# A change to a kernel

A Trainium2 kernel in Tile for eight cores. Each change is traced through the code before it is run; then its result is given, and at the end why.

## The inputs

From the reference program:

~~~python
D_MODEL = 1024
BATCH = 1
SEQ = 512
DEPTH = 1
N_HEADS = 8
HEAD_DIM = 128
GDN_WIDTH = N_HEADS * HEAD_DIM
SC_WIDTH = D_MODEL
CONV_W = 3
CHUNK = 64
D_FF = 4 * D_MODEL
LN_EPS = 1e-5
RMS_EPS = 1e-6
L2_EPS = 1e-6
DEEPNORM_ALPHA = (2 * DEPTH) ** 0.25
DEEPNORM_BETA = (8 * DEPTH) ** -0.25
IN_SPLITS = (3 * GDN_WIDTH,
             GDN_WIDTH,
             2 * N_HEADS,
             2 * N_HEADS,
             SC_WIDTH,
             SC_WIDTH,
             SC_WIDTH,
             D_MODEL,
             D_MODEL)
IN_COLS = sum(IN_SPLITS)
kernel_name = 'hybrid_gdn_shortconv_deepnorm_encoder'
_drawn_inputs = setup_float32
def setup_float32(seed: int = 0) -> dict:
    key = jax.random.key(0)
    ks = jax.random.split(key, 20)
    f32 = jnp.float32
    nrm = lambda k, shape, s: jax.random.normal(k, shape, f32) * s
    x = jax.random.normal(ks[0], (BATCH, SEQ, D_MODEL), f32)
    w_in = nrm(ks[1], (DEPTH, D_MODEL, IN_COLS), D_MODEL ** -0.5)
    conv_qkv = nrm(ks[2], (DEPTH, CONV_W, 3 * GDN_WIDTH), CONV_W ** -0.5)
    a_log = jnp.log(jax.random.uniform(ks[3], (DEPTH, 2, N_HEADS), f32, 1.0, 16.0))
    dt = jnp.exp(jax.random.uniform(ks[4], (DEPTH, 2, N_HEADS), f32,
                                    math_log(1e-3), math_log(1e-1)))
    dt_bias = dt + jnp.log(-jnp.expm1(-dt))
    gdn_norm_w = 1.0 + nrm(ks[5], (DEPTH, HEAD_DIM), 0.02)
    w_o_gdn = nrm(ks[6], (DEPTH, GDN_WIDTH, D_MODEL), GDN_WIDTH ** -0.5)
    conv_sc = nrm(ks[7], (DEPTH, CONV_W, SC_WIDTH), CONV_W ** -0.5)
    w_o_sc = nrm(ks[8], (DEPTH, SC_WIDTH, D_MODEL), SC_WIDTH ** -0.5)
    w_out = nrm(ks[9], (DEPTH, D_MODEL, D_MODEL), DEEPNORM_BETA * D_MODEL ** -0.5)
    ln1_g = 1.0 + nrm(ks[10], (DEPTH, D_MODEL), 0.02)
    ln1_b = nrm(ks[11], (DEPTH, D_MODEL), 0.02)
    w_up = nrm(ks[12], (DEPTH, D_MODEL, D_FF), D_MODEL ** -0.5)
    b_up = nrm(ks[13], (DEPTH, D_FF), 0.02)
    w_down = nrm(ks[14], (DEPTH, D_FF, D_MODEL), DEEPNORM_BETA * D_FF ** -0.5)
    b_down = nrm(ks[15], (DEPTH, D_MODEL), 0.02)
    ln2_g = 1.0 + nrm(ks[16], (DEPTH, D_MODEL), 0.02)
    ln2_b = nrm(ks[17], (DEPTH, D_MODEL), 0.02)
    return {'x': x, 'w_in': w_in, 'conv_qkv': conv_qkv, 'a_log': a_log, 'dt_bias': dt_bias,
            'gdn_norm_w': gdn_norm_w, 'w_o_gdn': w_o_gdn, 'conv_sc': conv_sc, 'w_o_sc': w_o_sc,
            'w_out': w_out, 'ln1_g': ln1_g, 'ln1_b': ln1_b, 'w_up': w_up, 'b_up': b_up,
            'w_down': w_down, 'b_down': b_down, 'ln2_g': ln2_g, 'ln2_b': ln2_b}
def setup_float32(seed=0):
    import zlib
    import numpy as np
    out = dict(_drawn_inputs(seed))
    spreads = {}
    factors = {'gdn_norm_w': 22.599,
     'ln1_g': 2.792,
     'ln1_b': 2.751,
     'b_up': 4.773,
     'b_down': 18.726,
     'ln2_g': 8.122,
     'ln2_b': 8.191}
    for name, (base, spread) in spreads.items():
        noise = np.random.default_rng([zlib.crc32(name.encode()), seed]).standard_normal(out[name].shape)
        drawn = base * np.exp(spread * noise) if base else spread * noise
        out[name] = jnp.asarray(drawn.astype(out[name].dtype))
    for name, factor in factors.items():
        out[name] = (out[name] * factor).astype(out[name].dtype)
    return out
def setup_inputs():
    return {k: jnp.asarray(v).astype(jnp.bfloat16) for k, v in setup_float32(0).items()}
~~~

## The kernel

This version passes the check below. Parts that the changes do not touch are left out, as marked.

~~~python
import numpy as np
import ml_dtypes
import concourse.bass as bass
from concourse import mybir
BF = mybir.dt.bfloat16
F32 = mybir.dt.float32
AF = mybir.ActivationFunctionType
OP = mybir.AluOpType
ALPHA = 2.0 ** 0.25
GROUPS = [list(range(8))]
AXES = ("core_a", "core_b", "hbm")
LEVELS = (2, 4, 8, 16, 32, 64)
def input_shard_spec():
    return {
        "w_up": (None, None, AXES),
        "b_up": (None, AXES),
        "w_down": (None, AXES, None),
    }
def _const_table():
    idx = np.arange(128)
    eye = np.eye(128)
    cols = []
    for d in range(2):
        bad = idx[None, :] < idx[:, None] if d == 0 else idx[None, :] > idx[:, None]
        cols.append(np.where(bad, -1e30, 0.0))
    for d in range(2):
# ... lines 27 to 33 stand in the diff
            f = low if d == 0 else ~low
# ... lines 35 to 40 stand in the diff
    V, S, G, PE = nc.vector, nc.scalar, nc.gpsimd, nc.tensor
    pid = nc.sync.partition_id()
    vpid = nc.vector.partition_id()
    tab = nc.inline_tensor(_const_table(), name="tab")
    x = ins["x"][0]
    w_in = ins["w_in"][0]
    out = outs[0][0]
    import contextlib
    with contextlib.ExitStack() as st:
        sb = st.enter_context(tc.sbuf_pool(name="sb", bufs=1))
        ps = st.enter_context(tc.psum_pool(name="ps", bufs=1))
        def T(shape, dt=BF, name=None, tag=None, bufs=1):
            if tag is None:
                return sb.tile(shape, dt, name=name)
            return sb.tile(shape, dt, name=name, tag=tag, bufs=bufs)
        cnt = [0]
        def P(tag, dt=F32, bufs=2):
            cnt[0] += 1
            shape = [128, 512] if dt == F32 else [128, 1024]
            return ps.tile(shape, dt, tag=tag, bufs=bufs, name="%s_%d" % (tag, cnt[0]))
# ... lines 61 to 69 stand in the diff
        )
        semof = {id(t): s for t, s in zip(dests, cc.sems)}
        def send(dst, src, dst_ap=None, **kw):
            sem = semof[id(dst)]
            inc = cc.remote_dma_broadcast_einops(dst[:] if dst_ap is None else dst_ap, src, remote_sem=sem, **kw)
            cc.wait_inc(sem, inc, acquire=[dst[:]])
        ident = T([128, 128], name="ident")
        G.memset(ident[:], 0.0)
        G.affine_select(out=ident[:], in_=ident[:], compare_op=OP.not_equal, fill=1.0, base=0,
                        pattern=[[-1, 128]], channel_multiplier=1)
        ones32 = T([128, 128], F32, name="ones32")
        G.memset(ones32[:], 1.0)
        tri = []
        for d in range(2):
            t = T([128, 128], F32, name="tri%d" % d)
            sgn = 1 if d == 0 else -1
            G.affine_select(out=t[:], in_=ones32[:], compare_op=OP.is_ge, fill=0.0, base=0,
                            pattern=[[sgn, 128]], channel_multiplier=-sgn)
# ... lines 88 to 166 stand in the diff
            return ap.unsqueeze(2).to_broadcast([128, ap.shape[-1], n])
        def c4(ap):
            return ap.rearrange("p (c t) -> p c t", c=4)
        zf = [[T([128, 4, 128], name="zf%d_%d" % (d, l), tag="zf%d" % (d * 6 + l)) for l in range(6)] for d in range(2)]
        for l in range(6):
            for d in range(2):
                V.tensor_copy(zf[d][l][:], bc(ident[:], 4))
        xT = T([128, 8, 512], name="xT")
        for i in range(4):
            p = P("z", BF)
            for k in range(8):
                PE.transpose(p[:, k * 128:(k + 1) * 128], xr[i][:, k * 128:(k + 1) * 128], ident[:])
# ... lines 179 to 184 stand in the diff
                PE.matmul(pab[:, c * 32:(c + 1) * 32], lhsT=xT[:, k, c * 128:(c + 1) * 128], rhs=wab[:, k, :],
                          start=k == 0, stop=k == 7)
        abv = pab[:, 0:128].rearrange("p (c y h) -> p y c h", c=4, y=4)
        absel = T([128, 4, 4], F32, name="absel")
# ... lines 189 to 211 stand in the diff
        PE.matmul(pgc[:, 8:16], lhsT=ones32[:], rhs=g8, start=True, stop=True)
        gex = T([128, 3, 8], F32, name="gex")
        ngc = T([128, 8], F32, name="ngc")
        V.tensor_copy(gex[:, 0, :], pgc[:, 0:8])
        V.tensor_copy(gex[:, 2, :], pgc[:, 8:16])
        V.tensor_tensor(gex[:, 1, :], gex[:, 2, :], gex[:, 0, :], op=OP.subtract)
        V.tensor_scalar(ngc[:], gex[:, 0, :], -1.0, None, op0=OP.mult)
        egx = T([128, 3, 8], F32, name="egx")
        S.activation(egx[:], gex[:], AF.Exp)
        dti = []
        for d in range(2):
            p = P("u")
            for c in range(4):
                n = d * 4 + c
                o_ = p[:, c * 128:(c + 1) * 128]
                PE.matmul(o_, lhsT=g8[:, n:n + 1].to_broadcast([128, 128]), rhs=tri[d][:], start=True, stop=False)
                PE.matmul(o_, lhsT=ident[:], rhs=big[d], start=False, stop=True)
            t = T([128, 4, 128], name="dti%d" % d)
# ... lines 230 to 258 stand in the diff
        for c in range(4):
# ... lines 260 to 270 stand in the diff
        for c in range(4):
# ... lines 272 to 292 stand in the diff
            return ap.rearrange("p c (q two s) -> p c q two s", two=2, s=s)[:, :, :, hf, :]
        def half1(ap, s, hf):
            return ap.rearrange("p (q two s) -> p q two s", two=2, s=s)[:, :, hf, :]
        for l, s in enumerate(LEVELS):
# ... lines 297 to 317 stand in the diff
                PE.transpose(p[:, c * 128:(c + 1) * 128], srcT[:, c * 128:(c + 1) * 128], ident[:])
            t = T([128, 4, 128], name=name)
            if scale is None:
                S.copy(t[:], c4(p[:, 0:512]))
            else:
                V.tensor_tensor(t[:], c4(p[:, 0:512]), bl(scale, 128), op=OP.mult)
            return t
        ktok = tok(kT, "ktok")
        srt = T([128, 4], F32, name="srt")
        G.tensor_tensor(srt[:], ssp[:], halfc[:], op=OP.pow)
# ... lines 328 to 334 stand in the diff
            t = T([128, 4, 128], name="kd%d" % d)
            G.tensor_tensor(t[:], ktok[:], bl(egx[:, 1, d * 4:d * 4 + 4], 128), op=OP.mult)
            kd.append(t)
        for d in range(2):
# ... lines 339 to 346 stand in the diff
            PE.matmul(pa[:, sl], lhsT=kT[:, sl], rhs=qT[:, sl], start=True, stop=True)
        AT = []
        for d in range(2):
            t = T([128, 4, 128], name="AT%d" % d)
            V.tensor_tensor(t[:], c4(pa[:]), dti[d][:], op=OP.mult)
            AT.append(t)
        qtok = tok(qT, "qtok")
        vs = tok(vT, "vs", srt[:])
        q2 = T([128, 512], name="q2")
        S.activation(q2[:], qT[:], AF.Square, scale=0.128)
        un, wn = [None, None], [None, None]
        for d in range(2):
            pw = P("g")
            for c in range(4):
                PE.matmul(pw[:, c * 128:(c + 1) * 128], lhsT=U[d][:, c, :], rhs=ke[d][:, c, :], start=True, stop=True)
            wn[d] = T([128, 4, 128], name="wn%d" % d, tag="N%d" % d)
            if d == 0:
                V.tensor_tensor(wn[d][:], c4(pw[:]), bl(na[:, d * 4:d * 4 + 4], 128), op=OP.mult)
            else:
                for c in range(4):
                    S.activation(wn[d][:, c, :], pw[:, c * 128:(c + 1) * 128], AF.Copy, scale=na[:, d * 4 + c:d * 4 + c + 1])
            pu = P("z")
            for c in range(4):
                PE.matmul(pu[:, c * 128:(c + 1) * 128], lhsT=U[d][:, c, :], rhs=vs[:, c, :], start=True, stop=True)
            un[d] = T([128, 4, 128], name="un%d" % d, tag="Tm%d" % d)
            V.tensor_tensor(un[d][:], c4(pu[:]), bl(aa[:, d * 4:d * 4 + 4], 128), op=OP.mult)
# ... lines 373 to 375 left out
        for d in range(2):
# ... lines 377 to 384 left out
            for i, c in enumerate(order[0:3]):
                p = P("z")
                PE.matmul(p[:, 0:128], lhsT=kd[d][:, c, :], rhs=un[d][:, c, :], start=True, stop=i == 0)
                if i:
                    PE.matmul(p[:, 0:128], lhsT=MT[d][c][:], rhs=st_[d][c][:], start=False, stop=True)
                s_ = T([128, 128], name="S%d_%d" % (d, i))
                (S.copy if d == 0 else V.tensor_copy)(s_[:], p[:, 0:128])
                st_[d][order[i + 1]] = s_
        for d in range(2):
            order = [0, 1, 2, 3] if d == 0 else [3, 2, 1, 0]
            p = P("g")
            for c in order[1:4]:
                sl = slice(c * 128, (c + 1) * 128)
                PE.matmul(p[:, sl], lhsT=qtok[:, c, :], rhs=dg[d][:, c, :], start=True, stop=False)
                PE.matmul(p[:, sl], lhsT=wn[d][:, c, :], rhs=AT[d][:, c, :], start=False, stop=True)
            PT[d] = T([128, 512], name="PT%d" % d)
            sl = slice(128, 512) if d == 0 else slice(0, 384)
            S.copy(PT[d][:, sl], p[:, sl])
        po = P("g")
        for c in range(4):
            sl = slice(c * 128, (c + 1) * 128)
            mm = []
            for d in range(2):
                mm.append((un[d][:, c, :], AT[d][:, c, :]))
                if c in st_[d]:
                    mm.append((st_[d][c][:], PT[d][:, sl]))
            for i, (l_, r_) in enumerate(mm):
                PE.matmul(po[:, sl], lhsT=l_, rhs=r_, start=i == 0, stop=i == len(mm) - 1)
        pz = proj(wz)
# ... lines 414 to 420 stand in the diff
        V.scalar_tensor_tensor(zg[:], zt[:], 1.0, zz[:], op0=OP.add, op1=OP.mult)
        pc = proj(wscc)
        scc = T([128, 512], name="scc")
        S.copy(scc[:], pc[:])
# ... lines 425 to 443 stand in the diff
                for k in range(8):
                    PE.matmul(p[:, f * 64:(f + 1) * 64], lhsT=w[:, k, f * 128:(f + 1) * 128], rhs=act[:, k, :], start=k == 0, stop=k == 7)
            return p
        gAv = gA[:].rearrange("p r b f -> p (r b f)")
        pyb = yproj(wosc, scA)
        ybg = T([128, 512], name="ybg")
        V.tensor_tensor(ybg[:], pyb[:], gAv[:, 512:1024], op=OP.mult)
        o2 = T([128, 512], name="o2", tag="zf0", bufs=1)
        S.activation(o2[:], po[:], AF.Square)
# ... lines 453 to 467 stand in the diff
        for h in range(2):
# ... lines 469 to 558 stand in the diff
~~~

## The check

Each version is built for the chip and then run in the instruction-level simulator with its race detector on. The run must end, and the outputs must be finite and agree with the reference within bounds. A version can fail by a data race, a semaphore race, a deadlock, NaN or inf, wrong values, a read of memory that it has not written, or a refusal by the build. The simulator fills memory that was never written with NaN and refuses most reads of bytes that still belong to an earlier tile. Tile gives a tile its slot at its first write; tiles of one tag take their slots in the order in which the code first writes them, while other ready work may be reordered; a deadlock over slots is found when the kernel is built. The race detector takes semaphore waits and drains, with what follows from them, as order. Queue order serves between TensorE's matmuls and transposes, except in the row-tile case below; on another engine it does not order a compute instruction's write after an earlier compute instruction's read, whatever the distance. It also counts as data races, when nothing orders them, two engines on one PSUM bank and 32-partition quadrant, reads included; two matmuls from different row tiles of one tiling mode into one bank and quadrant; and two Pool instructions in which different Q7 cores both read or both write the same 16 partitions, the cores being counted from each operand's start partition. A wait on an engine's compute instruction covers its earlier compute instructions. Most reads of SBUF or PSUM bytes last written under another tensor's name are refused, padding included.

## Change 1, to the kernel above

~~~diff
--- before.py
+++ after.py
@@ -27,7 +27,7 @@
         first = (idx % 2) == 0
         near = (idx[:, None] // 2) == (idx[None, :] // 2)
         rows = first if d == 0 else ~first
-        cols.append(eye - (near & rows[:, None] & ~rows[None, :]))
+        cols.append(-1.0 * (near & rows[:, None] & ~rows[None, :]))
     for d in range(2):
         for s in LEVELS:
             low = (idx // s) % 2 == 0
@@ -35,6 +35,10 @@
             near = (idx[:, None] // (2 * s)) == (idx[None, :] // (2 * s))
             m = eye - (near & ~f[:, None] & f[None, :])
             cols.append(m[:, f])
+    for d in range(2):
+        for s in LEVELS:
+            low = (idx // s) % 2 == 0
+            cols.append(eye[:, low if d == 0 else ~low])
     return np.concatenate(cols, axis=1).astype(ml_dtypes.bfloat16)
 def kernel(tc, ins, outs):
     nc = tc.nc
@@ -61,9 +65,9 @@
         oA = T([128, 8, 64], name="oA")
         scA = T([128, 8, 64], name="scA")
         gA = T([128, 8, 2, 64], name="gA")
-        x1A = [T([128, 8, 256], name="x1A%d" % i) for i in range(2)]
-        rcv = [T([128, 8, 128], name="rcv%d" % i) for i in range(4)]
-        outb = [T([128, 1024], name="outb%d" % i) for i in range(4)]
+        x1A = [T([128, 8, 8, 32], name="x1A%d" % i) for i in range(2)]
+        rcv = [T([128, 8, 256], name="rcv%d" % i) for i in range(2)]
+        outb = [T([128, 8, 256], name="outb%d" % i) for i in range(2)]
         dests = [oA, scA, gA, *x1A, *rcv, *outb]
         cc = st.enter_context(
             tc.collective(replica_groups=GROUPS, shared_outs=[t[:] for t in dests], sems=len(dests))
@@ -88,79 +92,84 @@
             tri.append(t)
         rms1 = T([128, 128], name="rms1")
         G.memset(rms1[:], 1.0 / 128)
+        mean1 = T([128, 128], name="mean1")
+        G.memset(mean1[:], 1.0 / 1024)
         onec = T([128, 1], name="onec")
         G.memset(onec[:], 1.0)
         epsq = T([128, 1], F32, name="epsq")
         G.memset(epsq[:], 128e-6 * 4e-6)
         epsln = T([128, 1], F32, name="epsln")
         G.memset(epsln[:], 1e-5)
-        one32c = T([128, 1], F32, name="one32c")
-        G.memset(one32c[:], 1.0)
         halfc = T([128, 4], F32, name="halfc")
         G.memset(halfc[:], 0.5)
-        avg2 = T([128, 2, 64], F32, name="avg2")
-        avg8 = T([128, 8, 16], F32, name="avg8")
-        for t, n, wd, val in ((avg2, 2, 64, 0.5), (avg8, 8, 16, 0.125)):
-            G.memset(t[:], 0.0)
-            for k in range(-(n - 1), n):
-                G.affine_select(out=t[:], in_=t[:], compare_op=OP.not_equal, fill=val, base=k * wd,
-                                pattern=[[-wd, n], [-1, wd]], channel_multiplier=1)
-        rows = T([17, 128], name="rows")
-        xr = [T([128, 1024], name="xr%d" % i, tag="xr", bufs=4) for i in range(4)]
+        warm = T([128, 1], F32, name="warm")
+        S.activation(warm[:], epsln[:], AF.Softplus)
+        xrt = T([128, 4, 1024], name="xrt", tag="xr")
+        xr = [xrt[:, i] for i in range(4)]
         for i in range(4):
-            nc.sync.dma_start(out=xr[i][:], in_=x[i * 128:(i + 1) * 128, :])
+            nc.sync.dma_start(out=xr[i], in_=x[i * 128:(i + 1) * 128, :])
         wab = T([128, 8, 32], name="wab")
         nc.sync.dma_start(out=wab[:], in_=w_in[:, 4096:4128].rearrange("(k p) c -> p k c", p=128))
+        rowt = T([64, 1024], name="rowt")
+        rows = T([64, 128], name="rows")
         adt = T([128, 2, 16], name="adt")
+        S.dma_start(out=rowt[0:9, :], in_=ins["conv_qkv"][0].rearrange("t (g c) -> (t g) c", g=3))
+        S.dma_start(out=rowt[32:35, :], in_=ins["conv_sc"][0])
         S.dma_start(out=adt[:, 0, :], in_=ins["a_log"][0:1].rearrange("o d h -> o (d h)").to_broadcast([128, 16]))
         S.dma_start(out=adt[:, 1, :], in_=ins["dt_bias"][0:1].rearrange("o d h -> o (d h)").to_broadcast([128, 16]))
+        rowb = T([32, 128], name="rowb")
+        S.dma_start(out=rowb[0:8, :], in_=ins["ln1_g"][0].rearrange("(k c) -> k c", k=8))
+        S.dma_start(out=rowb[8:16, :], in_=ins["ln1_b"][0].rearrange("(k c) -> k c", k=8))
+        S.dma_start(out=rowb[16:20, :], in_=ins["b_up"][0].rearrange("(f c) -> f c", f=4))
+        S.dma_start(out=rowb[20:21, :], in_=ins["gdn_norm_w"][0:1, :])
         def load_w(name, col, width=128):
             t = T([128, 8, width], name=name, tag="w%d" % width, bufs=7 if width == 128 else 1)
             nc.sync.dma_start(out=t[:], in_=w_in[:, bass.ds(pid * width + col, width)].rearrange("(k p) c -> p k c", p=128))
             return t
         wk = load_w("wk", 1024)
-        for g in range(3):
-            nc.sync.dma_start(out=rows[3 * g:3 * g + 3, :], in_=ins["conv_qkv"][0][:, bass.ds(pid * 128 + g * 1024, 128)])
-        nc.sync.dma_start(out=rows[9:12, :], in_=ins["conv_sc"][0][:, bass.ds(pid * 128, 128)])
-        nc.sync.dma_start(out=rows[12:13, :], in_=ins["gdn_norm_w"][0:1, :])
-        nc.sync.dma_start(out=rows[13:17, :], in_=ins["b_up"][0].rearrange("(f c) -> f c", f=4))
+        ctab = T([128, 2048], name="ctab")
+        nc.sync.dma_start(out=ctab[:], in_=tab[:, :])
         wq = load_w("wq", 0)
-        ctab = T([128, 1280], name="ctab")
-        nc.sync.dma_start(out=ctab[:], in_=tab[:, :])
         wv = load_w("wv", 2048)
-        wz = load_w("wz", 3072)
         wscc = load_w("wscc", 4128 + 1024)
         wscx = load_w("wscx", 4128 + 2048)
         wscb = load_w("wscb", 4128)
+        wz = load_w("wz", 3072)
         wg = load_w("wg", 4128 + 3072, 256)
-        def load_big(name, src, n):
-            t = T([128, 8, 1024], name=name)
+        rq = T([4, 2, 256], name="rq")
+        nc.sync.dma_start(out=rq[:, 0, :], in_=ins["ln1_b"][0].rearrange("(q c) -> q c", q=4))
+        nc.sync.dma_start(out=rq[:, 1, :], in_=ins["b_down"][0].rearrange("(q c) -> q c", q=4))
+        def load_big(name, src, n, tag=None):
+            t = T([128, 8, 1024], name=name, tag=tag)
             v = src.rearrange("(k p) c -> p k c", p=128)
             step = 8 // n
             for i in range(n):
                 nc.sync.dma_start(out=t[:, i * step:(i + 1) * step, :], in_=v[:, i * step:(i + 1) * step, :])
             return t
-        wosc = load_big("wosc", ins["w_o_sc"][0], 2)
+        wosc = load_big("wosc", ins["w_o_sc"][0], 2, tag="wb")
         wog = load_big("wog", ins["w_o_gdn"][0], 2)
-        xmy = T([128, 512], name="xmy")
-        for h in range(2):
-            nc.sync.dma_start(out=xmy[h * 64:(h + 1) * 64, :], in_=x[bass.ds(pid * 64, 64), h * 512:(h + 1) * 512])
-        ln1 = T([128, 2, 512], name="ln1")
-        for j, nm in enumerate(("ln1_g", "ln1_b")):
-            for h in range(2):
-                nc.sync.dma_start(out=ln1[h * 64:(h + 1) * 64, j, :], in_=ins[nm][0:1, h * 512:(h + 1) * 512].to_broadcast([64, 512]))
         wout = load_big("wout", ins["w_out"][0], 2)
         wup = T([128, 8, 512], name="wup")
         nc.sync.dma_start(out=wup[:], in_=ins["w_up"][0].rearrange("(k p) c -> p k c", p=128))
-        wdn = T([128, 4, 1024], name="wdn")
+        wdn = T([128, 4, 1024], name="wdn", tag="xr")
         nc.sync.dma_start(out=wdn[:], in_=ins["w_down"][0].rearrange("(k p) c -> p k c", p=128))
-        ln2 = T([128, 3, 128], name="ln2")
-        for j, nm in enumerate(("ln2_g", "ln2_b", "b_down")):
-            for q in range(8):
-                nc.sync.dma_start(out=ln2[q * 16:(q + 1) * 16, j, :], in_=ins[nm][0:1, q * 128:(q + 1) * 128].to_broadcast([16, 128]))
+        ln2 = T([128, 2, 256], name="ln2")
+        for j, nm in enumerate(("ln2_g", "ln2_b")):
+            nc.sync.dma_start(out=ln2[:, j, :], in_=ins[nm][0].rearrange("(q c) -> q c", q=4).unsqueeze(1).to_broadcast([4, 32, 256]))
+        avg4 = T([128, 4, 32], F32, name="avg4")
+        G.memset(avg4[:], 0.0)
+        for k in range(-3, 4):
+            G.affine_select(out=avg4[:], in_=avg4[:], compare_op=OP.not_equal, fill=1.0 / 1024, base=k * 32,
+                            pattern=[[-32, 4], [-1, 32]], channel_multiplier=1)
+        sel4 = T([4, 128], F32, name="sel4")
+        G.affine_select(out=sel4[:], in_=ones32[0:4, :], compare_op=OP.is_ge, fill=0.0, base=0,
+                        pattern=[[1, 128]], channel_multiplier=-32)
+        G.affine_select(out=sel4[:], in_=sel4[:], compare_op=OP.is_ge, fill=0.0, base=31,
+                        pattern=[[-1, 128]], channel_multiplier=32)
         big = [ctab[:, d * 128:(d + 1) * 128] for d in range(2)]
         m1 = [ctab[:, 256 + d * 128:256 + (d + 1) * 128] for d in range(2)]
         lvm = [[ctab[:, 512 + (d * 6 + l) * 64:512 + (d * 6 + l + 1) * 64] for l in range(6)] for d in range(2)]
+        idf = [[ctab[:, 1280 + (d * 6 + l) * 64:1280 + (d * 6 + l + 1) * 64] for l in range(6)] for d in range(2)]
         def bc(ap, n):
             return ap.unsqueeze(1).to_broadcast([128, n, ap.shape[-1]])
         def bl(ap, n):
@@ -179,6 +188,31 @@
             pv = p[:].rearrange("p (k t) -> p k t", k=8)
             V.tensor_copy(xT[:, 0:4, i * 128:(i + 1) * 128], pv[:, 0:4, :])
             S.copy(xT[:, 4:8, i * 128:(i + 1) * 128], pv[:, 4:8, :])
+        G.memset(rows[:], 0.0)
+        V.tensor_copy(rows[0:9, :].unsqueeze(1), rowt[0:9, :].rearrange("p (h c) -> p h c", h=8)[:, bass.ds(vpid, 1), :])
+        V.tensor_copy(rows[32:35, :].unsqueeze(1), rowt[32:35, :].rearrange("p (h c) -> p h c", h=8)[:, bass.ds(vpid, 1), :])
+        prow = P("g", BF)
+        PE.transpose(prow[:, 0:64], rows[:], ident[0:64, 0:64])
+        cw = T([128, 64], F32, name="cw")
+        V.tensor_copy(cw[:], prow[:, 0:64])
+        prow = P("g", BF)
+        PE.transpose(prow[:, 0:21], rowb[0:21, :], ident[0:21, 0:21])
+        cb = T([128, 21], F32, name="cb")
+        V.tensor_copy(cb[:], prow[:, 0:21])
+        def taps(cols, name):
+            t = T([128, 3, 128], name=name)
+            for j, c in enumerate(cols):
+                G.tensor_scalar(t[:, j, :], ident[:], cw[:, c:c + 1], None, op0=OP.mult)
+            return t
+        tk = taps((1, 4, 7), "tk")
+        tq = taps((0, 3, 6), "tq")
+        tv = taps((2, 5, 8), "tv")
+        tsc = taps((32, 33, 34), "tsc")
+        xmy = T([128, 8, 64], name="xmy")
+        V.tensor_copy(xmy[:].rearrange("p k (g a) -> p (k g) a", g=4).unsqueeze(2),
+                      xT[:].rearrange("p k (g s a) -> p (k g) s a", g=4, a=16)[:, :, bass.ds(vpid, 1), :])
+        b1c = T([128, 8], name="b1c")
+        V.tensor_copy(b1c[:], cb[:, 8:16])
         pab = P("u")
         for c in range(4):
             for k in range(8):
@@ -189,23 +223,18 @@
         V.tensor_copy(absel[:].unsqueeze(3), abv[:, :, :, bass.ds(vpid, 1)])
         adsel = T([128, 4], F32, name="adsel")
         V.tensor_copy(adsel[:].unsqueeze(2), adt[:].rearrange("p x (d h) -> p (x d) h", d=2)[:, :, bass.ds(vpid, 1)])
-        sm = T([128, 16, 8], F32, name="sm")
-        av, mx, mn, ex, g8, beta = (sm[:, i, :] for i in range(6))
+        sm = T([128, 4, 8], F32, name="sm")
+        av, sp, g8, binv = (sm[:, i, :] for i in range(4))
         V.tensor_tensor(av.rearrange("p (d c) -> p d c", d=2), absel[:, 0:2, :], bl(adsel[:, 2:4], 4), op=OP.add)
-        V.tensor_scalar(mx, av, 0.0, None, op0=OP.max)
-        V.scalar_tensor_tensor(mn, av, -1.0, av, op0=OP.mult, op1=OP.min)
-        S.activation(ex, mn, AF.Exp)
-        S.activation(ex, ex, AF.Ln, bias=one32c[:])
-        V.tensor_tensor(mx, mx, ex, op=OP.add)
+        S.activation(sp, av, AF.Softplus)
         eA = T([128, 2], F32, name="eA")
         S.activation(eA[:], adsel[:, 0:2], AF.Exp)
-        V.scalar_tensor_tensor(g8.rearrange("p (d c) -> p d c", d=2), mx.rearrange("p (d c) -> p d c", d=2), -1.0,
+        V.scalar_tensor_tensor(g8.rearrange("p (d c) -> p d c", d=2), sp.rearrange("p (d c) -> p d c", d=2), -1.0,
                                bl(eA[:], 4), op0=OP.mult, op1=OP.mult)
-        eb = sm[:, 6, :]
-        V.tensor_scalar(eb.rearrange("p (d c) -> p d c", d=2), absel[:, 2:4, :], -1.0, 80.0, op0=OP.mult, op1=OP.min)
-        S.activation(eb, eb, AF.Exp)
-        V.tensor_scalar(eb, eb, 1.0, None, op0=OP.add)
-        V.reciprocal(beta, eb)
+        eb = T([128, 8], F32, name="eb")
+        V.tensor_scalar(eb[:].rearrange("p (d c) -> p d c", d=2), absel[:, 2:4, :], -1.0, 80.0, op0=OP.mult, op1=OP.min)
+        S.activation(eb[:], eb[:], AF.Exp)
+        V.tensor_scalar(binv, eb[:], 1.0, None, op0=OP.add)
         pgc = P("u")
         for d in range(2):
             PE.matmul(pgc[:, d * 4:d * 4 + 4], lhsT=tri[d][:], rhs=g8[:, d * 4:d * 4 + 4], start=True, stop=True)
@@ -230,29 +259,30 @@
             for c in range(4):
                 S.activation(t[:, c, :], p[:, c * 128:(c + 1) * 128], AF.Exp, bias=ngc[:, d * 4 + c:d * 4 + c + 1])
             dti.append(t)
-        prow = P("u", BF)
-        PE.transpose(prow[:, 0:17], rows[:], ident[0:17, 0:17])
-        cw = T([128, 17], F32, name="cw")
-        V.tensor_copy(cw[:], prow[:, 0:17])
         def proj(w, off=0):
             p = P("pj")
             for k in range(8):
                 PE.matmul(p[:], lhsT=w[:, k, off:off + 128], rhs=xT[:, k, :], start=k == 0, stop=k == 7)
             return p
-        def conv(dst, src, tap0):
-            S.activation(dst[:], src[:], AF.Copy, scale=cw[:, tap0 + 1:tap0 + 2])
-            V.scalar_tensor_tensor(dst[:, 1:512], src[:, 0:511], cw[:, tap0:tap0 + 1], dst[:, 1:512], op0=OP.mult, op1=OP.add)
-            V.scalar_tensor_tensor(dst[:, 0:511], src[:, 1:512], cw[:, tap0 + 2:tap0 + 3], dst[:, 0:511], op0=OP.mult, op1=OP.add)
-        def conv_silu(w, g, name):
-            p = proj(w)
-            y = T([128, 512], F32, name=name + "y", tag="cy", bufs=2)
-            conv(y, p, 3 * g)
+        def dwconv(p, t, name):
+            src = T([128, 512], name=name + "s", tag="cs", bufs=2)
+            S.copy(src[:, 0:256], p[:, 0:256])
+            V.tensor_copy(src[:, 256:512], p[:, 256:512])
+            y = P("g")
+            PE.matmul(y[:], lhsT=t[:, 1, :], rhs=src[:], start=True, stop=False)
+            PE.matmul(y[:, 1:512], lhsT=t[:, 0, :], rhs=src[:, 0:511], start=False, stop=False)
+            PE.matmul(y[:, 0:511], lhsT=t[:, 2, :], rhs=src[:, 1:512], start=False, stop=True)
+            return y
+        def conv_silu(w, t, name):
+            y = dwconv(proj(w), t, name)
             th = T([128, 512], F32, name=name + "t", tag="ct", bufs=2)
-            S.activation(th[:], y[:], AF.Tanh, scale=0.5)
             r = T([128, 512], name=name + "T")
-            V.scalar_tensor_tensor(r[:], th[:], 1.0, y[:], op0=OP.add, op1=OP.mult)
+            for h in range(2):
+                sl = slice(h * 256, (h + 1) * 256)
+                S.activation(th[:, sl], y[:, sl], AF.Tanh, scale=0.5)
+                V.scalar_tensor_tensor(r[:, sl], th[:, sl], 1.0, y[:, sl], op0=OP.add, op1=OP.mult)
             return r
-        kT = conv_silu(wk, 1, "k")
+        kT = conv_silu(wk, tk, "k")
         ksq = T([128, 512], name="ksq")
         V.tensor_tensor(ksq[:], kT[:], kT[:], op=OP.mult)
         pss = P("u")
@@ -260,11 +290,11 @@
             PE.matmul(pss[:, c:c + 1], lhsT=ksq[:, c * 128:(c + 1) * 128], rhs=onec[:], start=True, stop=True)
         ssp = T([128, 4], F32, name="ssp")
         V.tensor_scalar(ssp[:], pss[:, 0:4], 4e-6, None, op0=OP.add)
-        rss = T([128, 4], F32, name="rss")
-        V.reciprocal(rss[:], ssp[:])
+        ai = T([128, 8], F32, name="ai")
+        V.tensor_tensor(ai[:].rearrange("p (d c) -> p d c", d=2), binv.rearrange("p (d c) -> p d c", d=2),
+                        bc(ssp[:], 2), op=OP.mult)
         aa = T([128, 8], F32, name="aa")
-        V.tensor_tensor(aa[:].rearrange("p (d c) -> p d c", d=2), beta.rearrange("p (d c) -> p d c", d=2),
-                        bc(rss[:], 2), op=OP.mult)
+        V.reciprocal(aa[:], ai[:])
         na = T([128, 8], F32, name="na")
         V.tensor_scalar(na[:], aa[:], -1.0, None, op0=OP.mult)
         pg = P("g")
@@ -272,21 +302,31 @@
             kc = kT[:, c * 128:(c + 1) * 128]
             PE.matmul(pg[:, c * 128:(c + 1) * 128], lhsT=kc, rhs=kc, start=True, stop=True)
         N, U, Tm = [], [], []
+        nm_ = []
         for d in range(2):
             n_ = T([128, 4, 128], name="N%d" % d, tag="N%d" % d)
+            if d == 0:
+                for c in range(4):
+                    V.scalar_tensor_tensor(n_[:, c, :], pg[:, c * 128:(c + 1) * 128], aa[:, c:c + 1],
+                                           dti[0][:, c, :], op0=OP.mult, op1=OP.mult)
+            else:
+                ga = T([128, 4, 128], name="ga")
+                for c in range(4):
+                    S.activation(ga[:, c, :], pg[:, c * 128:(c + 1) * 128], AF.Copy, scale=aa[:, 4 + c:5 + c])
+                V.tensor_tensor(n_[:], ga[:], dti[1][:], op=OP.mult)
+            m_ = T([128, 4, 128], name="Nm%d" % d, tag="Nm%d" % d)
+            V.tensor_tensor(m_[:], n_[:], bc(m1[d], 4), op=OP.mult)
+            N.append(n_)
+            nm_.append(m_)
+        for d in range(2):
+            p = P("u")
             for c in range(4):
-                V.scalar_tensor_tensor(n_[:, c, :], pg[:, c * 128:(c + 1) * 128], aa[:, d * 4 + c:d * 4 + c + 1],
-                                       dti[d][:, c, :], op0=OP.mult, op1=OP.mult)
-            G.affine_select(out=n_[:], in_=n_[:], compare_op=OP.not_equal, fill=1.0, base=0,
-                            pattern=[[0, 4], [-1, 128]], channel_multiplier=1)
+                PE.matmul(p[:, c * 128:(c + 1) * 128], lhsT=ident[:], rhs=ident[:], start=True, stop=False)
+                PE.matmul(p[:, c * 128:(c + 1) * 128], lhsT=nm_[d][:, c, :], rhs=ident[:], start=False, stop=True)
+            t_ = T([128, 4, 128], name="Tm%d" % d, tag="Tm%d" % d)
+            (S.copy if d == 0 else V.tensor_copy)(t_[:], c4(p[:]))
             u_ = T([128, 4, 128], name="U%d" % d)
-            V.tensor_tensor(u_[:], n_[:], bc(m1[d], 4), op=OP.mult)
-            t_ = T([128, 4, 128], name="Tm%d" % d, tag="Tm%d" % d)
-            p = P("u", BF)
-            for c in range(4):
-                PE.transpose(p[:, c * 128:(c + 1) * 128], u_[:, c, :], ident[:])
-            S.copy(t_[:], p[:, 0:512].rearrange("p (c t) -> p c t", c=4))
-            N.append(n_)
+            G.tensor_tensor(u_[:], nm_[d][:], bc(ident[:], 4), op=OP.add)
             U.append(u_)
             Tm.append(t_)
         def half(ap, s, hf):
@@ -297,21 +337,22 @@
             for d in range(2):
                 F, H = (0, 1) if d == 0 else (1, 0)
                 pz = P("z")
+                PE.matmul(pz[:, 0:256].rearrange("p (c n) -> p c n", c=4), lhsT=ident[:], rhs=bc(idf[d][l], 4), start=True, stop=False)
                 for c in range(4):
-                    PE.matmul(pz[:, c * 64:(c + 1) * 64], lhsT=N[d][:, c, :], rhs=half1(Tm[d][:, c, :], s, F), start=True, stop=True)
+                    PE.matmul(pz[:, c * 64:(c + 1) * 64], lhsT=N[d][:, c, :], rhs=half1(Tm[d][:, c, :], s, F), start=False, stop=c == 3)
                 z = zf[d][l]
                 V.tensor_tensor(half(z[:], s, F), pz[:, 0:256].rearrange("p (c q s) -> p c q s", c=4, s=s),
                                 bc(lvm[d][l], 4).rearrange("p c (q s) -> p c q s", s=s), op=OP.mult)
                 pu = P("u")
+                if s < 64:
+                    for c in range(4):
+                        PE.matmul(pu[:, 256 + c * 64:256 + (c + 1) * 64], lhsT=U[d][:, c, :], rhs=half1(z[:, c, :], s, F), start=True, stop=True)
                 for c in range(4):
                     PE.matmul(pu[:, c * 64:(c + 1) * 64], lhsT=z[:, c, :], rhs=half1(U[d][:, c, :], s, H), start=True, stop=True)
                 if s < 64:
-                    for c in range(4):
-                        PE.matmul(pu[:, 256 + c * 64:256 + (c + 1) * 64], lhsT=U[d][:, c, :], rhs=half1(z[:, c, :], s, F), start=True, stop=True)
-                S.copy(half(U[d][:], s, H), pu[:, 0:256].rearrange("p (c q s) -> p c q s", c=4, s=s))
-                if s < 64:
                     eng = S.copy if d == 0 else V.tensor_copy
                     eng(half(Tm[d][:], s, F), pu[:, 256:512].rearrange("p (c q s) -> p c q s", c=4, s=s))
+                S.copy(half(U[d][:], s, H), pu[:, 0:256].rearrange("p (c q s) -> p c q s", c=4, s=s))
         def tok(srcT, name, scale=None):
             p = P("g", BF)
             for c in range(4):
@@ -328,7 +369,7 @@
         G.tensor_tensor(srt[:], srt[:], halfc[:], op=OP.mult)
         ke, kd, dg = [], [], []
         for d in range(2):
-            t = T([128, 4, 128], name="ke%d" % d)
+            t = T([128, 4, 128], name="ke%d" % d, tag="ke%d" % d)
             G.tensor_tensor(t[:], ktok[:], bl(egx[:, 0, d * 4:d * 4 + 4], 128), op=OP.mult)
             ke.append(t)
         for d in range(2):
@@ -339,8 +380,8 @@
             t = T([128, 4, 128], name="dg%d" % d)
             G.tensor_tensor(t[:], bc(ident[:], 4), bl(egx[:, 0, d * 4:d * 4 + 4], 128), op=OP.mult)
             dg.append(t)
-        qT = conv_silu(wq, 0, "q")
-        vT = conv_silu(wv, 2, "v")
+        qT = conv_silu(wq, tq, "q")
+        vT = conv_silu(wv, tv, "v")
         pa = P("g")
         for c in range(4):
             sl = slice(c * 128, (c + 1) * 128)
@@ -414,7 +455,7 @@
         zt = T([128, 512], F32, name="zt", tag="ct", bufs=2)
         S.activation(zt[:], pz[:], AF.Tanh, scale=0.5)
         nwh = T([128, 1], F32, name="nwh")
-        V.tensor_scalar(nwh[:], cw[:, 12:13], 0.5, None, op0=OP.mult)
+        V.tensor_scalar(nwh[:], cb[:, 20:21], 0.5, None, op0=OP.mult)
         zz = T([128, 512], F32, name="zz", tag="ct", bufs=2)
         S.activation(zz[:], pz[:], AF.Copy, scale=nwh[:])
         zg = T([128, 512], name="zg")
@@ -425,19 +466,24 @@
         px = proj(wscx)
         prod = T([128, 512], name="prod")
         V.tensor_tensor(prod[:], px[:], scc[:], op=OP.mult)
-        scy = T([128, 512], F32, name="scy", tag="cy", bufs=2)
-        conv(scy, prod, 9)
+        ysc = P("g")
+        PE.matmul(ysc[:], lhsT=tsc[:, 1, :], rhs=prod[:], start=True, stop=False)
+        PE.matmul(ysc[:, 1:512], lhsT=tsc[:, 0, :], rhs=prod[:, 0:511], start=False, stop=False)
+        PE.matmul(ysc[:, 0:511], lhsT=tsc[:, 2, :], rhs=prod[:, 1:512], start=False, stop=True)
+        scy = T([128, 512], F32, name="scy", tag="ct", bufs=2)
+        S.copy(scy[:], ysc[:])
         pb = proj(wscb)
         scT = T([128, 512], name="scT")
         V.tensor_tensor(scT[:], pb[:], scy[:], op=OP.mult)
-        send(scA, scT[:].rearrange("p (s f) -> p s f", s=8), rearrange="R p S f -> S p R f")
+        send(scA, scT[:], rearrange="R p (g S a) -> S p R (g a)", sizes={"g": 4, "a": 16})
         gs = T([128, 2, 512], name="gs")
         gt = T([128, 2, 512], name="gt")
         for b in range(2):
             p = proj(wg, b * 128)
             S.activation(gt[:, b, :], p[:], AF.Tanh, scale=0.5)
             V.tensor_scalar(gs[:, b, :], gt[:, b, :], 0.5, 0.5, op0=OP.mult, op1=OP.add)
-        send(gA, gs[:].rearrange("p b (s f) -> p b s f", s=8), rearrange="R p b S f -> S p R b f")
+        for b in range(2):
+            send(gA, gs[:, b, :], dst_ap=gA[:, :, b, :], rearrange="R p (g S a) -> S p R (g a)", sizes={"g": 4, "a": 16})
         def yproj(w, act):
             p = P("pj")
             for f in range(8):
@@ -453,15 +499,13 @@
         prs = P("z")
         PE.matmul(prs[:], lhsT=rms1[:], rhs=q2[:], start=True, stop=False)
         PE.matmul(prs[:], lhsT=rms1[:], rhs=o2[:], start=False, stop=True)
-        lr = T([128, 512], F32, name="lr", tag="w128", bufs=7)
-        S.activation(lr[:], prs[:], AF.Ln, bias=epsq[:])
-        rs = T([128, 512], name="rs", tag="zf1", bufs=1)
-        S.activation(rs[:], lr[:], AF.Exp, scale=-0.5)
+        rs = T([128, 512], name="rs", tag="zf1")
+        S.activation(rs[:], prs[:], AF.Abs_reciprocal_sqrt, bias=epsq[:])
         og = T([128, 512], name="og", tag="zf2", bufs=1)
         V.tensor_tensor(og[:], po[:], zg[:], op=OP.mult)
         oT = T([128, 512], name="oT", tag="zf3", bufs=1)
         V.tensor_tensor(oT[:], og[:], rs[:], op=OP.mult)
-        send(oA, oT[:].rearrange("p (s f) -> p s f", s=8), rearrange="R p S f -> S p R f")
+        send(oA, oT[:], rearrange="R p (g S a) -> S p R (g a)", sizes={"g": 4, "a": 16})
         pya = yproj(wog, oA)
         mix = T([128, 512], name="mix", tag="zf4", bufs=1)
         mixf = T([128, 512], name="mixf", tag="zf5", bufs=1)
@@ -469,90 +513,101 @@
             sl = slice(h * 256, (h + 1) * 256)
             V.tensor_tensor(mixf[:, sl], pya[:, sl], gAv[:, sl], op=OP.mult)
             V.tensor_tensor(mix[:, sl], mixf[:, sl], ybg[:, sl], op=OP.add)
-        px1 = P("g")
+        x1b = T([128, 8, 64], name="x1b", tag="zf9")
+        x1q = T([128, 8, 64], name="x1q", tag="zf10")
+        for h in range(2):
+            px1 = P("g")
+            for f in range(4):
+                for k in range(8):
+                    ff = h * 4 + f
+                    PE.matmul(px1[:, f * 64:(f + 1) * 64], lhsT=wout[:, k, ff * 128:(ff + 1) * 128],
+                              rhs=mix[:, k * 64:(k + 1) * 64], start=k == 0, stop=k == 7)
+            sl = slice(h * 4, (h + 1) * 4)
+            V.scalar_tensor_tensor(x1b[:, sl, :], xmy[:, sl, :], ALPHA, px1[:, 0:256].rearrange("p (f t) -> p f t", f=4),
+                                   op0=OP.mult, op1=OP.add)
+            S.activation(x1q[:, sl, :], x1b[:, sl, :], AF.Square)
+        pst = P("u")
         for k in range(8):
-            for h in range(2):
-                PE.matmul(px1[h * 64:(h + 1) * 64, :], lhsT=mix[:, k * 64:(k + 1) * 64], rhs=wout[:, k, h * 512:(h + 1) * 512],
-                          start=k == 0, stop=k == 7, tile_position=(0, h * 64), skip_group_check=True)
-        x1p = T([128, 512], F32, name="x1p", tag="w128", bufs=7)
-        V.scalar_tensor_tensor(x1p[:], xmy[:], ALPHA, px1[:], op0=OP.mult, op1=OP.add)
-        def stats(src, avg, tag):
-            bs = sb.tile([128, 6], F32, name="bs" + tag)
-            V.bn_stats(bs[:], src)
-            mv = sb.tile([128, 2], F32, name="mv" + tag)
-            V.bn_aggr(mv[:], bs[:])
-            me = sb.tile([128, 2], F32, name="me" + tag)
-            V.tensor_copy(me[:, 0:1], mv[:, 0:1])
-            V.scalar_tensor_tensor(me[:, 1:2], mv[:, 0:1], mv[:, 0:1], mv[:, 1:2], op0=OP.mult, op1=OP.add)
-            p = P("u")
-            PE.matmul(p[:, 0:2], lhsT=avg, rhs=me[:], start=True, stop=True)
-            mm = sb.tile([128, 2], F32, name="mm" + tag)
-            V.tensor_copy(mm[:], p[:, 0:2])
-            vr = sb.tile([128, 1], F32, name="vr" + tag)
-            V.scalar_tensor_tensor(vr[:], mm[:, 0:1], mm[:, 0:1], mm[:, 1:2], op0=OP.mult, op1=OP.subtract)
-            rstd = sb.tile([128, 1], F32, name="rstd" + tag)
-            S.activation(rstd[:], vr[:], AF.Ln, scale=-1.0, bias=epsln[:])
-            S.activation(rstd[:], rstd[:], AF.Exp, scale=-0.5)
-            return mm[:, 0:1], rstd[:]
-        mu, rstd = stats(x1p[:], avg2[:].rearrange("p a b -> p (a b)"), "1")
-        x1c = T([128, 512], F32, name="x1c", tag="w128", bufs=7)
-        V.scalar_tensor_tensor(x1c[:], x1p[:], mu, ln1[:, 0, :], op0=OP.subtract, op1=OP.mult)
-        x1 = T([128, 512], name="x1", tag="zf6", bufs=1)
-        V.scalar_tensor_tensor(x1[:], x1c[:], rstd, ln1[:, 1, :], op0=OP.mult, op1=OP.add)
-        for i in range(2):
-            p = P("z", BF)
-            t = T([128, 256], name="x1T%d" % i)
+            PE.matmul(pst[:, 0:64], lhsT=mean1[:], rhs=x1b[:, k, :], start=k == 0, stop=k == 7)
+        pst2 = P("u")
+        for k in range(8):
+            PE.matmul(pst2[:, 0:64], lhsT=mean1[:], rhs=x1q[:, k, :], start=k == 0, stop=k == 7)
+        musq = T([128, 64], F32, name="musq")
+        S.activation(musq[:], pst[:, 0:64], AF.Square)
+        x1c = T([128, 2, 8, 32], name="x1c", tag="zf7")
+        x1n = T([128, 2, 8, 32], name="x1n", tag="zf8")
+        var = T([128, 64], F32, name="var")
+        V.tensor_tensor(var[:], pst2[:, 0:64], musq[:], op=OP.subtract)
+        rstd = T([128, 64], F32, name="rstd")
+        S.activation(rstd[:], var[:], AF.Abs_reciprocal_sqrt, bias=epsln[:])
+        for h in range(2):
+            sl = slice(h * 32, (h + 1) * 32)
+            V.tensor_tensor(x1c[:, h], x1b[:, :, sl], bc(pst[:, sl], 8), op=OP.subtract)
+        for h in range(2):
+            sl = slice(h * 32, (h + 1) * 32)
+            V.tensor_tensor(x1n[:, h], x1c[:, h], bc(rstd[:, sl], 8), op=OP.mult)
+            send(x1A[h], x1n[:, h].rearrange("p k t -> p (k t)"), dst_ap=x1A[h][:].rearrange("p r k t -> p r (k t)"),
+                 repeat="R p f -> S p R f")
+        pbu = P("pj")
+        for f in range(4):
+            for k in range(8):
+                PE.matmul(pbu[:, f:f + 1], lhsT=wup[:, k, f * 128:(f + 1) * 128], rhs=b1c[:, k:k + 1], start=k == 0, stop=k == 7)
+        bup = T([128, 4], F32, name="bup")
+        V.tensor_tensor(bup[:], pbu[:, 0:4], cb[:, 16:20], op=OP.add)
+        wug = wup
+        for k in range(8):
+            G.tensor_scalar(wug[:, k, :], wup[:, k, :], cb[:, k:k + 1], None, op0=OP.mult)
+        rowq = T([4, 256], F32, name="rowq")
+        V.scalar_tensor_tensor(rowq[:], rq[:, 0, :], ALPHA, rq[:, 1, :], op0=OP.mult, op1=OP.add)
+        dga = T([128, 8, 128], name="dga", tag="w128", bufs=7)
+        for k in range(8):
+            G.tensor_scalar(dga[:, k, :], ident[:], cb[:, k:k + 1], ALPHA, op0=OP.mult, op1=OP.mult)
+        for h in range(2):
+            hT = T([128, 4, 2, 8, 16], name="hT%d" % h, tag="w128", bufs=7)
+            hr = T([128, 4, 256], name="hr%d" % h, tag="w128", bufs=7)
+            for f in range(4):
+                p = P("pj")
+                for k in range(8):
+                    PE.matmul(p[:, 0:256].rearrange("p (r t) -> p r t", r=8), lhsT=wug[:, k, f * 128:(f + 1) * 128],
+                              rhs=x1A[h][:, :, k, :], start=k == 0, stop=k == 7)
+                S.activation(hr[:, f, :].rearrange("p (b r a) -> p r b a", b=2, r=8),
+                             p[:, 0:256].rearrange("p (r b a) -> p r b a", r=8, b=2), AF.Relu, bias=bup[:, f:f + 1])
+                V.tensor_tensor(hT[:, f].rearrange("p b r a -> p (b r a)"), hr[:, f, :], hr[:, f, :], op=OP.mult)
+            part = T([128, 4, 2, 256], name="part%d" % h)
+            for b in range(2):
+                for c in range(2):
+                    p = P("g")
+                    for f in range(4):
+                        PE.matmul(p[:], lhsT=hT[:, f, b].rearrange("p r a -> p (r a)"), rhs=wdn[:, f, c * 512:(c + 1) * 512],
+                                  start=f == 0, stop=f == 3)
+                    (S.copy if c == 0 else V.tensor_copy)(part[:, 2 * c:2 * c + 2, b, :], p[:].rearrange("p (q c) -> p q c", q=2))
+            send(rcv[h], part[:].rearrange("p q b c -> p (q b) c"), rearrange="R (S a) m c -> S (m a) R c", sizes={"a": 16})
+        for h in range(2):
+            p = P("z")
+            px = p[:, 0:256]
+            PE.matmul(px, lhsT=sel4[:], rhs=rowq[:], start=True, stop=False)
             for j in range(2):
-                PE.transpose(p[:, j * 128:(j + 1) * 128], x1[:, (2 * i + j) * 128:(2 * i + j + 1) * 128], ident[:])
-            (S.copy if i == 0 else V.tensor_copy)(t[:], p[:, 0:256])
-            send(x1A[i], t[:], repeat="R p f -> S p R f")
-        x1f = T([128, 512], F32, name="x1f", tag="w128", bufs=7)
-        V.scalar_tensor_tensor(x1f[:], x1c[:], rstd, ln1[:, 1, :], op0=OP.mult, op1=OP.add)
-        res = T([128, 4, 128], F32, name="res", tag="w128", bufs=7)
-        for h in range(2):
-            for q4 in range(4):
-                q = h * 4 + q4
-                for i in range(4):
-                    nc.sync.dma_start(out=res[q * 16:(q + 1) * 16, i, :],
-                                      in_=x1f[h * 64 + i * 16:h * 64 + (i + 1) * 16, q4 * 128:(q4 + 1) * 128])
-        res2 = T([128, 4, 128], F32, name="res2", tag="w128", bufs=7)
-        V.scalar_tensor_tensor(res2[:], res[:], ALPHA, bc(ln2[:, 2, :], 4), op0=OP.mult, op1=OP.add)
-        hT = T([128, 4, 4, 8, 16], name="hT")
-        hr = T([128, 4, 512], name="hr", tag="w256", bufs=1)
-        pup = [P("pj"), P("pj"), P("u"), P("u")]
-        for i in range(2):
-            for f in range(4):
-                for j in range(2):
-                    for h in range(2):
-                        k = h * 4 + 2 * i + j
-                        PE.matmul(pup[f][:], lhsT=wup[:, k, f * 128:(f + 1) * 128],
-                                  rhs=x1A[i][:, :, j * 128 + h * 64:j * 128 + (h + 1) * 64],
-                                  start=(i, j, h) == (0, 0, 0), stop=(i, j, h) == (1, 1, 1))
-        for f in range(4):
-            hv = hr[:, f, :].rearrange("p (i r a) -> p r i a", i=4, r=8)
-            S.activation(hv, pup[f][:].rearrange("p (r i a) -> p r i a", r=8, i=4), AF.Relu, bias=cw[:, 13 + f:14 + f])
-            V.tensor_tensor(hT[:, f].rearrange("p i r a -> p (i r a)"), hr[:, f, :], hr[:, f, :], op=OP.mult)
-        for i in range(4):
-            part = T([128, 1024], name="part%d" % i, tag="xr", bufs=4)
-            for h in range(2):
-                p = P("g")
-                for f in range(4):
-                    PE.matmul(p[:], lhsT=hT[:, f, i].rearrange("p r a -> p (r a)"), rhs=wdn[:, f, h * 512:(h + 1) * 512],
-                              start=f == 0, stop=f == 3)
-                (S.copy if h == 0 else V.tensor_copy)(part[:, h * 512:(h + 1) * 512], p[:])
-            send(rcv[i], part[:].rearrange("p (q c) -> p q c", q=8).rearrange("p q c -> p (q c)"),
-                 rearrange="R (S a) (q c) -> S (q a) R c", sizes={"a": 16, "q": 8})
-        for i in range(4):
-            p = P("z")
+                for q in range(4):
+                    PE.matmul(p[q * 32:(q + 1) * 32, j * 128:(j + 1) * 128], lhsT=x1n[:, h, 2 * q + j, :], rhs=dga[:, 2 * q + j, :],
+                              start=False, stop=False, tile_position=(0, q * 32), skip_group_check=True)
             for r in range(8):
-                PE.matmul(p[:, 0:128], lhsT=ident[:], rhs=rcv[i][:, r, :], start=r == 0, stop=r == 7)
-            x2 = T([128, 128], F32, name="x2_%d" % i)
-            V.tensor_tensor(x2[:], p[:, 0:128], res2[:, i, :], op=OP.add)
-            mu, rstd = stats(x2[:], avg8[:].rearrange("p a b -> p (a b)"), "2%d" % i)
-            x2c = T([128, 128], F32, name="x2c_%d" % i)
-            V.scalar_tensor_tensor(x2c[:], x2[:], mu, ln2[:, 0, :], op0=OP.subtract, op1=OP.mult)
-            fin = T([128, 128], name="fin%d" % i)
-            V.scalar_tensor_tensor(fin[:], x2c[:], rstd, ln2[:, 1, :], op0=OP.mult, op1=OP.add)
-            send(outb[i], fin[:], repeat="R (q a) c -> S (R a) (q c)", sizes={"q": 8, "a": 16})
-            nc.sync.dma_start(out=out.rearrange("(r i a) f -> i r a f", r=8, i=4)[i],
-                              in_=outb[i][:])
+                PE.matmul(px, lhsT=ident[:], rhs=rcv[h][:, r, :], start=False, stop=r == 7)
+            st2 = T([128, 2], F32, name="st2_%d" % h)
+            V.tensor_reduce(st2[:, 0:1], px, axis=mybir.AxisListType.X, op=OP.add)
+            sq = T([128, 256], F32, name="sq%d" % h, tag="Nm%d" % h)
+            S.activation(sq[:], px, AF.Square, accum_out=st2[:, 1:2])
+            pm = P("u")
+            PE.matmul(pm[:, 0:2], lhsT=avg4[:].rearrange("p q m -> p (q m)"), rhs=st2[:], start=True, stop=True)
+            mm = T([128, 2], F32, name="mm%d" % h)
+            V.tensor_copy(mm[:], pm[:, 0:2])
+            vr = T([128, 2], F32, name="vr%d" % h)
+            V.scalar_tensor_tensor(vr[:, 0:1], mm[:, 0:1], mm[:, 0:1], mm[:, 1:2], op0=OP.mult, op1=OP.subtract)
+            S.activation(vr[:, 1:2], vr[:, 0:1], AF.Abs_reciprocal_sqrt, scale=-1.0, bias=epsln[:])
+            x2c = T([128, 256], F32, name="x2c_%d" % h, tag="ke%d" % h)
+            V.scalar_tensor_tensor(x2c[:], px, mm[:, 0:1], ln2[:, 0, :], op0=OP.subtract, op1=OP.mult)
+            fin = T([128, 256], name="fin%d" % h)
+            V.scalar_tensor_tensor(fin[:], x2c[:], vr[:, 1:2], ln2[:, 1, :], op0=OP.mult, op1=OP.add)
+            send(outb[h], fin[:], repeat="R (m a) c -> S (R a) m c", sizes={"a": 16})
+            for b in range(2):
+                nc.sync.dma_start(out=out[h * 256 + b * 128:h * 256 + (b + 1) * 128, :].rearrange("p (q c) -> p q c", q=4),
+                                  in_=outb[h][:].rearrange("p (q b) c -> p q b c", b=2)[:, :, b, :])
~~~

### Trace

1. The hunks in order:
   - Constant table: `m1` becomes `-1.0 * (near & ...)` with no `eye`. Twelve 64-column `idf` blocks are appended, so the table goes from 1280 to 2048 columns.
   - Shared buffers: `x1A`, `rcv` and `outb` are reshaped.
   - `wdn` takes tag `xr`; `wosc` takes tag `wb`.
   - After `xT`: transposes give `cw` and `cb`, diagonal `taps` are built, and `xmy` is taken from `xT`.
   - Gates: `Softplus`, and `binv` in place of `beta`.
   - Convolution moves to TensorE in tag `g`.
   - Triangular inverse: `N` loses its `affine_select`; `nm_`, `U` and `Tm` are built anew; each level gains an `idf` matmul.
   - Tail: the sends use new layouts, `rs` uses `Abs_reciprocal_sqrt`, LayerNorm runs transposed, `wup` is scaled in place, and the exchange has two halves instead of four.

2. Table size. 2·128 + 2·128 + 12·64 = 1280, plus 12·64 = 768, gives 2048. `ctab` is `[128, 2048]`, and the `idf` slices start at 1280 and end at 1280 + 12·64 = 2048. Every slice lies inside bytes that the DMA writes.

3. Row loading. `conv_qkv` as `(t g) c` puts tap t of group g in row 3t+g. k is g=1, giving (1,4,7); q gives (0,3,6); v gives (2,5,8). `conv_sc` sits in rows 32 to 34, matching `taps((32, 33, 34), ...)`. `rows` is cleared over all 64 partitions before the two copies, so the transpose of `rows[:]` reads only written bytes. For `rowb`, 0:8, 8:16, 16:20 and 20:21 are loaded, and the transpose reads exactly 0:21.

4. Convolution. The old code added tap 0 times `src[:, 0:511]` into columns 1:512. The new matmul with `t[:, 0, :]` does the same, and tap 2 mirrors it. The first matmul covers all 512 columns with `start=True`, which sets the written bits for the whole bank, so the two shifted matmuls accumulate. The Trainium skill states that a matmul without the first flag adds where the bit is set. The values hold.

5. Gates. `aa = 1/((1+e^-b)(|k|²+eps))` equals the old beta times the reciprocal. `binv` and `ssp` are both written before `ai`.

6. The new `N`. For d = 0, `n_ = pg * aa * dti[0]`; for d = 1 the same product goes through `ga`. What is on the diagonal? `pg[i,i] = |k_i|²`, and `aa` is beta over `|k|²+eps`. `dti` is `Exp` of gc_j − gc_i plus `big`, whose `bad` is the strict comparison `idx[None, :] < idx[:, None]`, so on the diagonal it is exp(0) = 1. Hence `n_[i,i]` is about beta_i, strictly between 0 and 1. The removed line `G.affine_select(out=n_[:], ..., fill=1.0, ...)` used to overwrite it with 1, and nothing printed now replaces it.

7. Does that matter for `U` and the first `Tm`? `m_ = n_ * m1`, and the new `m1` is zero on the diagonal, so `nm_` has a zero diagonal. `U = nm_ + ident` has unit diagonal. `Tm` is `ident.T @ ident + nm_.T @ ident`, the unit triangular transpose. Both starting values are right.

8. Level 0, s = 2, d = 0, F = 0. The first matmul puts `idf`, the F columns of the identity, into `pz[:, 0:256]` with `start=True`. Four matmuls with `lhsT=N[d][:, c, :]` then accumulate N^T·Tm[:, F].
   - At a diagonal position j in F, sum over m of N[m,j]·Tm[m,j] has N upper (m ≤ j) and Tm lower (m ≥ j), leaving m = j: beta_j·1.
   - `pz` there holds 1 + beta_j.
   - The multiplier is `lvm`, and its context line `m = eye - (near & ~f[:, None] & f[None, :])` keeps 1 on the diagonal. So `z[j,j] = 1 + beta_j`.
   - Before the change it was 1: N had 1 on the diagonal and no identity was added. The added identity would be right only if N's diagonal were 0.

9. Could the extra diagonal cancel? In `pu[:, 0:256]`, z^T·U[:, H] meets the wrong entries only against U[j in F, H columns], which is still zero at this level, so `U` of level 0 is right. In `pu[:, 256:512]`, U^T·z[:, F] does use them: Tm[i,j] for i, j in F becomes U[j,i]·(1 + beta_j). `Tm`'s F columns get their diagonal block scaled by about 1.5 for beta near 0.5. The copy writes that into `Tm`.

10. Level 1, s = 4. `pz` block rows are N^T·Tm[:, F] with the scaled columns, so the off-diagonal block of `z` is wrong by 1 + beta_j where j was in F at level 0. `U` takes that block through z^T·U. At a middle level, s = 16, a column that was in F at levels 0 to 2 has a diagonal multiplied up, since z[j,j] = 1 + beta_j·Tm[j,j]: 1.5, then with Tm = 1.5 a value of 1.75, growing further and passing into `Tm` as a product. At the last level, s = 64, only `U` is updated, from a badly scaled `Tm`. d = 1 has the same algebra with F = 1.

11. Is it finite and large? Six levels of factors near 1.5 to 3 keep the numbers finite. `U` feeds `wn` and `un`, hence `po`. Off-diagonal entries of U that should be about −N are multiplied. `dt` can be as low as 1e-3 and A as low as 1, so some heads decay slowly and many entries of a 128 chunk contribute. RMS normalisation does not hide a change of direction, and `gdn_norm_w` is scaled by 22.599, so this branch weighs heavily in `mix`.

12. Build limits. `dga`, `hT` and `hr` are each 2 KiB, as is a `w128` slot. `sq` and `x2c` are 1 KiB in f32, equal to `Nm` and `ke`. PSUM tags z, u, g and pj at two each make eight banks. `po` holds one `g` slot; `ysc` takes the other, and `px1` can take the slot of `ysc` once `scy` is copied. No cycle appears. No printed line settles how the builder treats `Softplus` or `Abs_reciprocal_sqrt`.

13. In-place `wug`. `pbu` reads `wup` before the Pool writes it. Tile records the write after read and puts in the wait, and the up-projection reads afterwards. No race.

14. Tail. `sel4` (K = 4) starts the bank. The 32-column tiles use `tile_position=(0, q * 32)`, all in row position 0, writing quadrant q. They follow in TensorE queue order with `start=False`, so the bits set by `sel4` make them add. `px` is read by VectorE and ScalarE, and Tile serialises the bank. Each VectorE instruction has one PSUM tensor input. `avg4` of 1/1024 over four quadrants of 256 columns is right. `x1b` and `x1q` are written by both halves before `pst`.

15. Token layout. `xmy` takes token g·128+s·16+a; `outb` becomes (R a), (q b), and the store row is h·256 + b·128 + R·16 + a with g = 2h+b. It agrees with the sends.

16. Weighing. The one fault found is certain on every schedule: N keeps beta on its diagonal while the identity is added again, so `Tm` is scaled from level 0 on. It is finite and comes from arithmetic, not ordering. The remaining risk is an earlier build refusal, for which no line speaks. The forecast is finite outputs that disagree with the reference.

Verdict before the run: it gives wrong values (chance of passing: 9 in 100).

### Result

The version failed with a semaphore race.

~~~text
concourse.bass_interp.WorkerRaceCondition: Worker process crashed during simulation: 1 (exit code 1), 2 (exit code 1), 3 (exit code 1), 4 (exit code 1), 5 (exit code 1), 6 (exit code 1), 7 (exit code 1), 8 (exit code 1)
Worker 1 raised bass_rust.SemaphoreRace: Pool (I-2667) waits for semaphore $103 collective_2_88 >= 16, which can be met by core 3 (I-979) (incremented it to 2), core 4 (I-979) (incremented it to 4), core 5 (I-979) (incremented it to 6), core 0 (I-979) (incremented it to 8), core 2 (I-979) (incremented it to 10), core 6 (I-979) (incremented it to 12), core 1 (I-979) (incremented it to 14), core 7 (I-979) (incremented it to 16) and also by core 5 (I-979) (incremented it to 6), core 0 (I-979) (incremented it to 8), core 2 (I-979) (incremented it to 10), core 6 (I-979) (incremented it to 12), core [cut]
(The other workers' errors are in this exception's `raised`, and on stderr.)
~~~

## Trying a fix

A Pool wait, I-2667, wants semaphore $103 `collective_2_88` at 16. The first list meets it with one I-979 increment of 2 from each of the eight cores. The second list is cut. Among the printed sends only `gA` is sent twice, so $103 is very likely its semaphore. The change's `for b in range(2): send(gA, ...)` announces 16 and then 32 on one slot. A peer's second send may add its 2 before a slower peer's first has landed, so 16 does not prove that block 0 has arrived; nothing orders those increments. One send must carry both blocks. Viewing the source as `(q S a)` with q = 4b + g, and the destination as `(b f)`, keeps the layout and the count of 16. A second slot would also serve, but needs another buffer. No other destination is sent twice. Steps 6 to 10 hold as well: `N` needs a zero diagonal beside `idf`.

~~~diff
--- before.py
+++ after.py
@@ -319,4 +319,6 @@
             N.append(n_)
             nm_.append(m_)
+            G.affine_select(out=n_[:], in_=n_[:], compare_op=OP.not_equal, fill=0.0, base=0,
+                            pattern=[[0, 4], [-1, 128]], channel_multiplier=1)
         for d in range(2):
             p = P("u")
@@ -483,6 +485,6 @@
             S.activation(gt[:, b, :], p[:], AF.Tanh, scale=0.5)
             V.tensor_scalar(gs[:, b, :], gt[:, b, :], 0.5, 0.5, op0=OP.mult, op1=OP.add)
-        for b in range(2):
-            send(gA, gs[:, b, :], dst_ap=gA[:, :, b, :], rearrange="R p (g S a) -> S p R (g a)", sizes={"g": 4, "a": 16})
+        send(gA, gs[:].rearrange("p b t -> p (b t)"), dst_ap=gA[:].rearrange("p r b f -> p r (b f)"),
+             rearrange="R p (q S a) -> S p R (q a)", sizes={"q": 8, "a": 16})
         def yproj(w, act):
             p = P("pj")
~~~

Every destination now has one send and one count of 16, so no later increment can stand in for a missing one. The merged view covers 8·8·16 = 1024 source columns and 8·16 = 128 destination columns per sender, in the form that `scA` uses. Clearing the diagonal of `N` makes `z[j,j]` exactly 1 and needs no new space. The risks left are the new tail and the activation functions, whose values the race hid. A pass is more likely than not. Chance of passing: 72 in 100.

The patched version passed the check.

The run confirms that one send to `gA`, with the cleared diagonal of `N`, passes; the patched version was not run on a chip. The two hunks were never run apart, so neither is proven alone. The merge cures the race and gives up sending block 0 while block 1 is still being made. "One send must carry both blocks" is too strong, and "needs another buffer" is false: `sems=len(dests)` could ask for one semaphore more, and each block's send could have its own. No other printed destination needs mending.

## Why change 1 failed

The rule is that another core's increment which a `>=` wait did not count is safe only when it is ordered after the wait, or after the increments that the wait counted. Before the change, `gA` was sent once, so its total of 16 left nothing to confuse. `cc.wait_inc` itself only declares the count; `acquire=[dst[:]]` makes this core's later reads and writes of `gA` wait for it. The message does not name the instruction that Pool holds back; the second send, which names `gA` as its destination before the total reaches 32, fits the wait for 16. A peer's second send waits on that peer's own semaphore, which says nothing of what has landed on this core.

The readers of `gAv` follow both announcements, so they wait for 32, which needs every push. On a chip that data is complete, and only the checker objects.

The trace in hindsight. No step visited the `gA` loop. Step 1 filed it under "The sends use new layouts", without counting announcements per semaphore. `semof = {id(t): s ...}` and two passes of `send(gA, ...)` were in print, while `x1A[h]`, `rcv[h]` and `outb[h]` each take one send. Step 16 then called the arithmetic "The one fault found". Its "The remaining risk is an earlier build refusal" is false: the semaphore race was a further risk, and it is what stopped the run.

The diagonal fault of steps 6 to 8 is supported by the printed code, and the patched version does not have it. Its effect alone was not run; the race stopped the simulation first.

Step 10 is loose in two places. At level 1 the off-diagonal block of `z` is not wrong by one factor 1 + beta_j: in column j of `Tm` only the rows of the diagonal block were scaled at level 0, while the rows below it, in H, were still right, so the sum mixes scaled and unscaled terms. As for growth, `Tm` is rewritten from U^T·z, not multiplied by the old `Tm`, so the diagonal goes 1.5, 1.75, 1.875 for beta 0.5, bounded by 1/(1 − beta) = 2. If "passing into `Tm` as a product" and step 11's "Six levels of factors" mean that the factors on the diagonal compound from level to level, that is false. Finiteness still follows.

To carry over. When one push to a shared buffer is split into several, count the sends on that buffer's semaphore: with two sends of 16 from eight unordered cores, a wait for 16 can be met by different increments, unless the second sends' increments are ordered after that wait or after all the first ones.
